# A change to a kernel

A Trainium2 kernel in raw Bass. Each change is traced through the code before it is run; then its result is given, and at the end why.

## The inputs

From the reference program:

~~~python
D_MODEL = 1024
BATCH = 1
SEQ = 1024
DEPTH = 1
DEC_BATCH = 8
DEC_SEQ = 1
PAST_LEN = 8192
PAGE_SIZE = 128
EPS = 1e-6
Q_BLOCK = 128
MLA_HEADS = 8
MLA_NOPE = 64
MLA_ROPE = 32
MLA_V = 64
Q_LORA = 256
KV_LORA = 128
ROPE_BASE = 10000.0
MLA_SCALE = (MLA_NOPE + MLA_ROPE) ** -0.5
DSA_HEADS = 8
DSA_HEAD_DIM = 64
DSA_SCALE = DSA_HEAD_DIM ** -0.5
IDX_HEADS = 8
IDX_DIM = 64
IDX_TOPK_MAX = 256
REL_BUCKETS = 32
REL_MAX_DIST = 128
N_EXPERTS = 64
TOP_K = 6
N_GROUPS = 8
TOPK_GROUPS = 4
D_EXPERT = 256
D_SHARED = 256
ROUTED_SCALE = 2.5
EXPERT_BLOCK = 128
MLA_OUT = MLA_HEADS * MLA_V
DSA_OUT = DSA_HEADS * DSA_HEAD_DIM
MIX_WIDTH = MLA_OUT + DSA_OUT
IN_SIZES = (Q_LORA, KV_LORA, MLA_ROPE, DSA_OUT, DSA_OUT, DSA_OUT, IDX_HEADS * IDX_DIM, IDX_DIM, IDX_HEADS)
D_IN = Q_LORA + KV_LORA + MLA_ROPE + 3 * DSA_OUT + IDX_HEADS * IDX_DIM + IDX_DIM + IDX_HEADS
kernel_name = 'hymba_mla_dsa_moe_adaln_step'
~~~

## The kernel

This version passes the check below. Parts that the changes do not touch are left out, as marked.

~~~python
import math
from contextlib import ExitStack
import numpy as np
import concourse.bass as bass
from concourse import mybir
F32 = mybir.dt.float32
I32 = mybir.dt.int32
U32 = mybir.dt.uint32
BF16 = mybir.dt.bfloat16
ALU = mybir.AluOpType
ACT = mybir.ActivationFunctionType
AX = mybir.AxisListType
RMAX = bass.bass_isa.ReduceOp.max
P = 128
D = 1024
KD = D // P
SEQ, NS, PAST, PAGE = 1024, 8, 8192, 128
NT = SEQ // P
# ... lines 19 to 21 left out
H, NOPE, ROPE, VD = 8, 64, 32, 64
# ... lines 23 to 28 left out
NE, TK, NG, TKG, DE = 64, 6, 8, 4, 256
# ... lines 30 to 34 left out
NC9 = NS + 1
# ... lines 36 to 44 left out
def shape_constants():
    c = {}
    i, j = np.arange(P)[:, None], np.arange(P)[None, :]
    c["ident"] = (i == j)
# ... lines 49 to 54 left out
    c["part"] = i
# ... lines 56 to 86 left out
    at, cols, n = {}, [], 0
    for k, v in c.items():
        at[k] = (n, v.shape[1])
# ... lines 90 to 92 left out
def rope_table():
    half = ROPE // 2
    inv = (np.float32(10000.0) ** (-np.arange(half, dtype=np.float32) / np.float32(half))).astype(np.float32)
# ... lines 96 to 99 left out
def build(nc, T):
    root = ExitStack()
    with root:
        sem_cache = {}
        def sem(name):
            if name not in sem_cache:
                sem_cache[name] = nc.alloc_semaphore(name)
            return sem_cache[name]
        stage_name = [""]
        def alloc(ctx):
            def sb(name, shape, dt=F32):
                return ctx.enter_context(nc.sbuf_tensor(stage_name[0] + name, shape, dt))
            def ps(name, dt=F32):
                return ctx.enter_context(nc.psum_tensor(stage_name[0] + name, [P, 512], dt))
            return sb, ps
        sb, _ = alloc(root)
        K = sb("K", [P, CONST.shape[1]])
        G = {"K": K, "c": lambda k: K[:, CONST_AT[k][0]:CONST_AT[k][0] + CONST_AT[k][1]]}
        for n in ("Aa", "Ba", "Af", "Bf"):
            G[n] = sb(n, [P, KD, NC9])
        G["lg"] = sb("lg", [P, NT + 1, NE])
        G["gate"] = sb("gate", [P, NT + 1, TK])
        G["slot"] = sb("slot", [P, NT + 1, 8], I32)
        G["expert"] = sb("expert", [3, P], I32)
        G["nblk"] = sb("nblk", [1, 2], I32)
        G["list"] = sb("list", [P, NBLK], I32)
        G["pages"] = sb("pages", [P, NS // 2], I32)
        G["pagef"] = sb("pagef", [P, NS // 2])
        G["SD"] = sb("SD", [P, NS // 2, PAGE + 1])
        G["thr"] = sb("sthr", [P, NS // 2])
        for st in (stage_ada, stage_in, stage_index, stage_prompt, stage_sample, stage_out, stage_dispatch, stage_routed,
                   stage_combine):
            stage_name[0] = st.__name__[6:] + "_"
            with ExitStack() as ctx:
                st(nc, T, G, sem, *alloc(ctx))
            nc.clear_and_free_semaphores(list(sem_cache.values()))
            nc.all_engine_barrier()
            sem_cache.clear()
def serial(eng, s):
    n = [0]
    def link(ins):
        n[0] += 1
        ins.then_inc(s, 1)
        eng.wait_ge(s, n[0])
# ... lines 144 to 162 stand in the diff
        def _(sp):
            sp.dma_start(K[:, :], T["const"]).then_inc(s_k, 16)
            sp.dma_start(cs[0:NS, :], T["c_sample"]).then_inc(s_c, 16)
# ... lines 166 to 183 stand in the diff
            pe.wait_ge(s_k, 16)
            pe.wait_ge(s_sc, 2)
            for k in range(KD):
                m = pe.transpose(pt[:, k * NC9:(k + 1) * NC9], sc[:, k * P:(k + 1) * P], c("ident")[0:NC9, 0:NC9])
# ... lines 188 to 211 stand in the diff
            dve.wait_ge(s_cT, 1)
# ... lines 213 to 222 stand in the diff
                link(dve.tensor_copy(G[b][:, :, :].rearrange("p k n -> p (k n)"), pg[:, 2 * j * n:(2 * j + 1) * n]))
                link(dve.tensor_tensor(G[a][:, :, :].rearrange("p k n -> p (k n)"),
                                       pg[:, (2 * j + 1) * n:(2 * j + 2) * n], one[:, :], ALU.add))
                link(dve.tensor_tensor(G[a][:, :, :], G[a][:, :, :],
                                       gT[:, j * KD:(j + 1) * KD].unsqueeze(2).to_broadcast([P, KD, NC9]), ALU.mult))
def tiles():
    return [(t, P if t < NT else NS) for t in range(NT + 1)]
def token_rows(prompt, sample, t):
    return prompt[t * P:(t + 1) * P, :] if t < NT else sample
def stage_in(nc, T, G, sem, sb, ps):
    c = G["c"]
    NTT = NT + 1
    R_ = [R for _, R in tiles()]
    Win = sb("Win", [P, KD, D_IN])
    x = sb("x", [P, D])
    xn = [sb(f"xn{i}", [P, D]) for i in range(2)]
    hT = [sb(f"hT{i}", [P, KD, P]) for i in range(2)]
    pr = [sb(f"pr{i}", [P, D_IN]) for i in range(3)]
    st, epst = sb("st", [P, 4, NTT]), sb("epst", [P, 1])
    Wq = sb("Wq", [P, 2, H * QK])
    Wkv = sb("Wkv", [P, H, NOPE + VD])
    gains = {n: sb("m_" + n, [P, w]) for n, w in (("g_q_lora", QL), ("g_kv_lora", KVL), ("g_mla_qn", NOPE), ("g_mla_qr", ROPE),
                                                  ("g_mla_kn", NOPE), ("g_mla_kr", ROPE), ("g_dsa_q", 64), ("g_dsa_k", 64))}
    cs = [sb(f"cs{i}", [P, ROPE]) for i in range(2)]
    ql, qlT, ckvT = sb("ql", [P, QL]), sb("qlT", [P, 2, P]), sb("ckvT", [P, P])
    ckv, krr, qkd, qm, km, vm, kir = ([sb(f"{n}{i}", sh) for i in range(2)] for n, sh in (
        ("ckv", [P, KVL]), ("krr", [P, ROPE]), ("qkd", [P, 1024]), ("qm", [P, H, QK]), ("km", [P, H, QK]), ("vm", [P, 512]),
        ("kir", [P, 2 * IDX])))
    tq = sb("tq", [P, 16, P])
    td = sb("td", [P, 13, P])
    sq = sb("sq", [P, 1024])
    r16 = sb("r16", [P, 3, 16])
    rt = sb("rt", [P, H, ROPE])
    pt = [ps("pt0"), ps("pt1")]
    pp = [ps("pp0"), ps("pp1")]
    pq, pk, pv = [ps("mq0"), ps("mq1")], ps("mk"), ps("mv")
    pA = pv
    cols = [(0, 512), (512, 1024), (1024, 1536), (1536, 2048), (2048, D_IN)]
    s_ss, s_rs, s_xn, s_t, s_h, s_p, s_e, s_eps, s_b, s_w2, s_v = (
        sem("in_" + n) for n in ("ss", "rstd", "xn", "t", "h", "p", "evac", "eps", "b", "weights", "v"))
    s_x, s_wc, s_cs = sem("in_x"), [sem(f"in_w{g}") for g in range(5)], [sem("in_cs0"), sem("in_cs1")]
    s_o, s_qT, s_ckT, s_q, s_root, s_rooted, s_rows, s_tT, s_te, s_rd, s_vc = (
        sem("mx_" + n) for n in ("o", "qT", "ckT", "q", "root", "rooted", "rows", "tT", "te", "stored", "vm"))
    NROOT = 7
    xp, xs = T["x_prompt"][0], T["x_sample"].rearrange("b s d -> (b s) d")
    with nc.Block() as block:
        @block.sync
        def _(sp):
# ... lines 271 to 277 left out
            for g, (a, b) in enumerate(cols):
# ... lines 279 to 285 left out
            for step in range(NTT + 2):
# ... lines 287 to 298 left out
                rs = slice(t * P, t * P + R)
# ... lines 300 to 320 left out
                ts = slice(t * P, t * P + R)
# ... lines 322 to 325 left out
                sp.sem_inc(s_rd, 1)
        @block.scalar
        def _(act):
# ... lines 329 to 357 left out
            for step in range(NTT + 2):
# ... lines 359 to 364 left out
                if t >= 0:
                    if t:
                        act.wait_ge(s_rd, t)
                    for b in range(8):
                        act.wait_ge(s_tT, 8 * t + b + 1)
                        if b < 4:
                            act.activation(tq[0:QK, 4 * b:4 * b + 4, :], pt[b % 2][0:QK, :].rearrange("p (a q) -> p a q", a=4),
                                           ACT.Copy).then_inc(s_te, 1)
                        else:
                            m = 4 if b < 7 else 1
                            act.activation(td[:, 4 * (b - 4):4 * (b - 4) + m, :], pt[b % 2][:, 0:m * P].rearrange("p (a q) -> p a q", a=m),
# ... lines 376 to 392 left out
        def _(pe):
            def turn_h(t):
# ... lines 395 to 402 left out
                for k in range(KD):
                    m = pe.transpose(pt[k // 4][:, (k % 4) * P:(k % 4) * P + R], xn[t % 2][0:R, k * P:(k + 1) * P],
                                     c("ident")[0:R, 0:R])
# ... lines 406 to 420 left out
            def turn_operands(t):
# ... lines 422 to 430 left out
                for b, srcs in enumerate(bank):
                    if 8 * t + b >= 2:
                        pe.wait_ge(s_te, 8 * t + b - 1)
                    for a, src in enumerate(srcs):
                        m = pe.transpose(pt[b % 2][0:src.shape[1], a * P:a * P + R], src, c("ident")[0:R, 0:R])
                    m.then_inc(s_tT, 1)
            def low_rank_turn(t):
# ... lines 438 to 440 left out
                I = c("ident")[0:R, 0:R]
# ... lines 442 to 473 left out
        def _(dve):
# ... lines 475 to 478 left out
            def link(ins):
                go(ins)
                dve.wait_ge(s_v, done[0])
            n = [0]
            def norm(parts, src, cnt, w, R):
# ... lines 484 to 489 left out
                link(dve.tensor_tensor(s3, src, r16[0:R, 2, 0:cnt].unsqueeze(2).to_broadcast([R, cnt, w]), ALU.mult))
                for dst, sl, gain in parts:
                    k = sl.stop - sl.start
                    go(dve.tensor_tensor(dst, s3[:, sl, :], gains[gain][0:R, :].unsqueeze(1).to_broadcast([R, k, w]), ALU.mult))
                dve.wait_ge(s_v, done[0])
            def rotate(dst, src, cnt, R, table):
                co = table[0:R, 0:16].unsqueeze(1).to_broadcast([R, cnt, 16])
                si = table[0:R, 16:32].unsqueeze(1).to_broadcast([R, cnt, 16])
                part = [sq[0:R, 256 * i:256 * i + cnt * 16].rearrange("p (c w) -> p c w", c=cnt) for i in range(4)]
                go(dve.tensor_tensor(part[0], src[:, :, 0:16], co, ALU.mult))
                go(dve.tensor_tensor(part[1], src[:, :, 16:32], si, ALU.mult))
                go(dve.tensor_tensor(part[2], src[:, :, 16:32], co, ALU.mult))
                link(dve.tensor_tensor(part[3], src[:, :, 0:16], si, ALU.mult))
                go(dve.tensor_tensor(dst[:, :, 0:16], part[0], part[1], ALU.subtract))
                link(dve.tensor_tensor(dst[:, :, 16:32], part[2], part[3], ALU.add))
# ... lines 505 to 508 left out
            def scale_h(t):
# ... lines 510 to 514 left out
                for k in range(KD):
                    src = pt[k // 4][:, (k % 4) * P:(k % 4) * P + R_[t]]
                    if t < NT:
                        dve.tensor_scalar(hT[t % 2][:, k, :], src, G["Aa"][:, k, NS:NC9], G["Ba"][:, k, NS:NC9],
                                          ALU.mult, ALU.add).then_inc(s_h, 1)
                    else:
                        dve.tensor_tensor(hT[t % 2][:, k, 0:NS], src, G["Aa"][:, k, 0:NS], ALU.mult).then_inc(s_b, 1)
                        dve.wait_ge(s_b, k + 1)
                        dve.tensor_tensor(hT[t % 2][:, k, 0:NS], hT[t % 2][:, k, 0:NS], G["Ba"][:, k, 0:NS],
                                          ALU.add).then_inc(s_h, 1)
            def mix(t):
# ... lines 526 to 530 left out
                u = lambda ap: ap.unsqueeze(1)
                v3 = lambda ap: ap.rearrange("p (h d) -> p h d", d=64)
                one = slice(0, 1)
                dve.wait_ge(s_e, 5 * t + 1)
                norm([(u(ql[0:R, :]), one, "g_q_lora")], u(p_[0:R, C_Q:C_Q + QL]), 1, QL, R)
                dve.sem_inc(s_qT, 1)
                norm([(u(ckv[k][0:R, :]), one, "g_kv_lora")], u(p_[0:R, C_KV:C_KV + KVL]), 1, KVL, R)
                dve.sem_inc(s_qT, 1)
                norm([(u(rt[0:R, 0, :]), one, "g_mla_kr")], u(p_[0:R, C_KR:C_KR + ROPE]), 1, ROPE, R)
# ... lines 540 to 544 left out
                dve.sem_inc(s_qT, 2)
                dve.wait_ge(s_e, 5 * t + 5)
                norm([(v3(qkd[k][0:R, 0:512]), slice(0, 8), "g_dsa_q"), (v3(qkd[k][0:R, 512:1024]), slice(8, 16), "g_dsa_k")],
# ... lines 548 to 554 left out
                norm([(qm[k][0:R, :, 0:NOPE], slice(0, 8), "g_mla_qn")], qm[k][0:R, :, 0:NOPE], 8, 64, R)
                norm([(rt[0:R, :, :], slice(0, 8), "g_mla_qr")], qm[k][0:R, :, NOPE:QK], 8, 32, R)
                rotate(qm[k][0:R, :, NOPE:QK], rt[0:R, :, :], 8, R, cs[k])
                norm([(km[k][0:R, :, 0:NOPE], slice(0, 8), "g_mla_kn")], km[k][0:R, :, 0:NOPE], 8, 64, R)
                link(dve.tensor_copy(km[k][0:R, :, NOPE:QK], u(krr[k][0:R, :]).to_broadcast([R, H, ROPE])))
                dve.sem_inc(s_rows, 1)
# ... lines 561 to 569 left out
def stage_prompt(nc, T, G, sem, sb, ps):
# ... lines 571 to 573 left out
    at = [sum(widths[FIRST:i]) for i in range(NT)]
# ... lines 575 to 593 left out
def index_and_select(nc, T, G, sem, sb, ps, kiT, U, bias, FIRST, widths, at, kmT, kdT, V):
# ... lines 595 to 608 left out
    pS = [[ps(f"iS{a}{b}") for b in range(2)] for a in range(2)]
    pB = [ps(f"iB{a}") for a in range(4)]
    pC = pS[0][0]
    s_k, s_wi, s_q, s_s, s_r, s_a, s_v, s_b, s_bd = (sem("ix_" + n) for n in ("k", "wi", "q", "s", "relu", "acc", "v", "bias", "biasd"))
    s_kv, s_rz, s_bit, s_c, s_p, s_bp = sem("ix_kv"), sem("ix_rz"), sem("ix_bit"), sem("ix_c"), sem("ix_p"), sem("ix_bp")
    per = NC + 5
    with nc.Block() as block:
        @block.sync
        def _(sp):
            sp.dma_start(kiT[:, :], T["tdT"][12, :, 0:SEQ]).then_inc(s_k, 16)
            sp.dma_start(wi[:, :, :], T["wi"][FIRST * P:SEQ, :].rearrange("(t p) h -> p t h", p=P)).then_inc(s_wi, 16)
            sp.wait_ge(s_rz, 2)
            for g in range(4):
                r = slice(NB_REL * g, NB_REL * (g + 1))
# ... lines 623 to 632 left out
            for g, name in enumerate(("vm", "vd")):
# ... lines 634 to 636 left out
        def _(pe):
            pe.wait_ge(s_k, 16)
# ... lines 639 to 641 left out
            for j in range(NSEL):
                pe.wait_ge(s_q, 16 * (j + 1))
                for h in range(H):
                    for m in range(n * EACH, min((n + 1) * EACH, 2 * P // 4)):
                        k = 4 * m
                        mm = pe.matmul(pB[k // 64][:, (k % 64) * H:(k % 64 + 4) * H], c("rel_onehot")[:, 255 - k:255 - k + P],
                                       rb[:, :, :].rearrange("p a h -> p (a h)"), start=True, stop=True)
                        if k == 2 * P - 4:
                            mm.then_inc(s_b, 1)
# ... lines 651 to 659 left out
            pe.wait_ge(s_c, 1)
# ... lines 661 to 679 left out
        def _(dve):
# ... lines 681 to 711 left out
            dve.sem_inc(s_c, 1)
# ... lines 713 to 727 left out
            dve.sem_inc(s_bit, 1)
# ... lines 729 to 764 left out
            dve.wait_ge(s_b, 1)
            for g in range(4):
                link(dve.tensor_copy(bias[:, :, 64 * g:64 * g + 64], pB[g][:, :].rearrange("p (k h) -> p h k", h=H)))
def attend(nc, T, G, sem, sb, ps, U, bias, FIRST, widths, at, kmT, kdT, V):
# ... lines 769 to 780 left out
    pS = [[ps(f"aS{a}{b}") for b in range(2)] for a in range(2)]
    pT = [ps("aT0"), ps("aT1")]
    pO = [ps("aO0"), ps("aO1")]
    names = ("S", "nm", "P", "T", "evd", "eva", "O", "on", "row", "mb", "st", "mx")
    s_S, s_nm, s_P, s_T, s_evd, s_eva, s_O, s_on, s_row, s_mb, s_st, s_mx = (sem("at_" + n) for n in names)
    s_q, s_out = [sem("at_q0"), sem("at_q1")], [sem("at_o0"), sem("at_o1")]
    items = [(i, g, h) for i in range(NT) for g in range(2) for h in range(H)]
    groups, gfirst = [], []
    for n, (i, g, h) in enumerate(items):
# ... lines 790 to 794 left out
    with nc.Block() as block:
        @block.sync
        def _(sp):
            def store(i):
                sp.wait_ge(s_on, 16 * (i + 1))
                sp.dma_start(T["omix"][i * P:(i + 1) * P, :], O[i % 2][:, :]).then_inc(s_out[i % 2], 16)
            for i in range(NT):
                if i >= 2:
                    sp.wait_ge(s_S, 16 * (i - 1))
                sl = slice(i * P, (i + 1) * P)
# ... lines 805 to 810 left out
            for s in s_out:
                sp.wait_ge(s, 16 * NT // 2)
        @block.gpsimd
        def _(pool):
# ... lines 815 to 817 left out
            for i in range(NT):
# ... lines 819 to 822 left out
                pool.tensor_tensor(mb[i % 2][:, :, 2 * P - w:2 * P], bias[:, :, 2 * P - w:2 * P],
                                   m.unsqueeze(1).to_broadcast([P, H, w]), ALU.add).then_inc(s_mb, 1)
        @block.tensor
        def _(pe):
# ... lines 827 to 840 left out
            def turn(n):
                pe.wait_ge(s_P, n + 1)
                for gi in range(gfirst[n], gfirst[n + 1]):
# ... lines 844 to 846 left out
                    for b in range(cnt):
                        m = pe.transpose(pT[gi % 2][:, b * P:(b + 1) * P], Pr[n % 2][:, (b0 + b) * P:(b0 + b + 1) * P], c("ident"))
# ... lines 849 to 896 left out
        def _(dve):
            dve.wait_ge(s_row, 2)
            nmx = [0]
            def scale_and_max(n):
# ... lines 901 to 909 left out
                for a, (z, e) in enumerate(parts):
# ... lines 911 to 924 left out
            def norm(n):
# ... lines 926 to 929 left out
                if g == 0 and h == 0 and i >= 2:
                    dve.wait_ge(s_out[i % 2], 16 * (i // 2))
# ... lines 932 to 941 left out
def scoped(nc):
    ctx = ExitStack()
    def sb(name, shape, dt=F32):
        return ctx.enter_context(nc.sbuf_tensor(name, shape, dt))
    def ps(name, w=512):
        return ctx.enter_context(nc.psum_tensor(name, [P, w], F32))
    return ctx, sb, ps
def stage_sample(nc, T, G, sem, sb, ps):
# ... lines 950 to 962 left out
def stage_index(nc, T, G, sem, sb, ps):
# ... lines 964 to 971 left out
    pT, pS, pq = [ps("dT0"), ps("dT1")], [ps("dS0"), ps("dS1")], ps("dq0")
    s_pg, s_q, s_w, s_pi, s_z, s_qt, s_qb, s_T, s_evd, s_eva, s_S, s_R, s_v, s_a = (
        sem("di_" + n) for n in ("pg", "q", "w", "pi", "z", "qt", "qb", "T", "evd", "eva", "S", "R", "v", "add"))
    s_k = [sem("di_k0"), sem("di_k1")]
# ... lines 976 to 980 left out
    with nc.Block() as block:
        @block.sync
        def _(sp):
# ... lines 984 to 987 left out
            for b in range(NS):
                sp.dma_start(WB[64 * (b % 2):64 * (b % 2) + 64, b // 2, :],
                             T["wi"][SEQ + b:SEQ + b + 1, :].to_broadcast([64, H])).then_inc(s_w, 16)
            sp.wait_ge(s_z, 1)
# ... lines 992 to 997 left out
        def _(pool):
# ... lines 999 to 1001 left out
            pool.sem_inc(s_z, 1)
            pool.wait_ge(s_pg, 16)
            for pr in range(NP2):
                if pr >= 2:
                    pool.wait_ge(s_T, 17 * (pr - 1))
                pool.indirect_dma_start(out=KI[pr % 2][:, 0:PAGE, :].rearrange("p s d -> p (s d)"), out_offset=None, in_=idx_pages,
                                        in_offset=bass.IndirectOffsetOnAxis(ap=pages[:, pr:pr + 1], axis=0)).then_inc(s_k[pr % 2], 16)
        @block.tensor
        def _(pe):
            pe.wait_ge(s_q, 32)
            for h in range(H):
                m = pe.transpose(pq[:, h * NS:(h + 1) * NS], qr[:, h, :, :].rearrange("b a d -> b (a d)"), c("ident")[0:NS, 0:NS])
            m.then_inc(s_qt, 1)
            def turn(u):
                pr, k = uses[u]
                if k == 0:
                    pe.wait_ge(s_k[pr % 2], 16 * (pr // 2 + 1))
# ... lines 1019 to 1021 left out
                for a in range(4 if k < 16 else 1):
                    s = 8 * k + 2 * a
                    src = KI[pr % 2][:, s:min(s + 2, PAGE + 1), :].rearrange("p s d -> p (s d)")
                    m = pe.transpose(pT[u % 2][0:src.shape[1], a * P:(a + 1) * P], src, c("ident"))
# ... lines 1026 to 1058 left out
        def _(act):
            for u, (pr, k) in enumerate(uses):
                if u % 2 == 0:
                    evac(act, u + 1)
                if k % 4 == 3 or k == 16:
# ... lines 1064 to 1068 left out
                    for half in range(2):
                        src = pS[b % 2][64 * half:64 * half + 64, 0:n * 32].rearrange("p (n q s h) -> p n q s h", q=2, s=2, h=H)
                        src = src[:, :, half, :, :] if k < 16 else src[:, :, half, 0:1, :]
                        m = 2 * n if k < 16 else 1
                        dst = RL[b % 2][64 * half:64 * half + 64, 0:m, :].rearrange("p (n s) h -> p n s h", n=n)
                        act.activation(dst, src, ACT.Relu, scale=IDX ** -0.5).then_inc(s_R, 1)
        @block.vector
        def _(dve):
# ... lines 1077 to 1080 left out
            dve.wait_ge(s_w, 16 * NS)
# ... lines 1082 to 1085 left out
            dve.sem_inc(s_qb, 1)
            evac(dve, 0)
            for u, (pr, k) in enumerate(uses):
                if u % 2:
                    evac(dve, u + 1)
                if k % 4 == 3 or k == 16:
# ... lines 1092 to 1095 left out
                    link(dve.tensor_tensor(r, r, WB[:, pr, :].unsqueeze(1).to_broadcast([P, m, H]), ALU.mult))
# ... lines 1097 to 1100 left out
def sample_mla(nc, T, G, sem, sb, ps, pagef):
# ... lines 1102 to 1127 left out
    M16, sums = sb("M16", [P, 2, H]), sb("sums", [P, 2, H])
# ... lines 1129 to 1133 left out
    pT, pN, pO = ps("eT0"), [ps("eN0"), ps("eN1")], ps("eO")
    pK = [ps("eK0", 1024), ps("eK1", 1024)]
    names = ("in", "idx", "v", "pp", "qt", "T", "ev", "KN", "sq", "red", "add", "z", "zi",
             "S", "fin", "mx", "am", "M", "ex", "pv", "on", "o2", "tm", "den", "g", "rr", "ot", "nc", "or")
    (s_in, s_idx, s_v, s_pp, s_qt, s_T, s_ev, s_KN, s_sq, s_red, s_add, s_z, s_zi,
# ... lines 1139 to 1153 left out
    per = len(uses) // NP2
# ... lines 1155 to 1162 left out
    with nc.Block() as block:
        @block.sync
        def _(sp):
# ... lines 1166 to 1171 left out
            sp.wait_ge(s_z, 1)
# ... lines 1173 to 1184 left out
        def _(pool):
# ... lines 1186 to 1190 left out
            pool.sem_inc(s_z, 1)
# ... lines 1192 to 1222 left out
        def _(pe):
            I8 = c("ident")[0:NS, 0:NS]
# ... lines 1225 to 1229 left out
            for h in range(H):
                m = pe.transpose(pK[h // 4][0:64, (h % 4) * P:(h % 4 + 1) * P], Wkv[:, h, 0:NOPE], c("ident"))
# ... lines 1232 to 1237 left out
            def turn(u):
# ... lines 1239 to 1248 left out
                for a in range(cnt):
# ... lines 1250 to 1253 left out
                    m = pe.transpose(pT[0:src.shape[1], a * P:(a + 1) * P], src, c("ident"))
# ... lines 1255 to 1281 left out
            def finish(pr, step):
# ... lines 1283 to 1291 left out
                elif step == 9:
                    pe.wait_ge(s_on, 2 * pr + 1)
                    pe.transpose(pO[:, 2 * P:2 * P + 16], o1[:, :], c("ident")[0:16, 0:16]).then_inc(s_ot, 1)
# ... lines 1295 to 1309 left out
        def _(act):
# ... lines 1311 to 1328 left out
            def exps(pr):
# ... lines 1330 to 1332 left out
                for a in range(2):
                    r = slice(64 * a, 64 * a + 64)
                    act.activation(P16[r, :, 8 * a:8 * a + 8], num_[pr % 2][r, :, :], ACT.Exp).then_inc(s_ex, 1)
            evac(0)
            for u, (pr, ch, k, cnt) in enumerate(uses):
# ... lines 1338 to 1352 left out
        def _(dve):
# ... lines 1354 to 1357 left out
            link(dve.tensor_scalar(idxf[:, :, :], pagef[:, :].unsqueeze(2).to_broadcast([P, NP2, 8]), 8.0, None, ALU.mult))
            link(dve.tensor_tensor(idx[:, :, :], idxf[:, :, :], c("iota")[:, 0:8].unsqueeze(1).to_broadcast([P, NP2, 8]), ALU.add))
            link(dve.tensor_copy(kidx[:, :], pagef[:, :]))
            dve.sem_inc(s_idx, 1)
            link(dve.tensor_tensor(qs[:, :, 0:NOPE], qs[:, :, 0:NOPE], gkn[:, :].unsqueeze(1).to_broadcast([NS, H, NOPE]), ALU.mult))
            dve.sem_inc(s_qt, 1)
# ... lines 1364 to 1366 left out
            for a in range(4):
                r = slice(32 * a, 32 * a + 32)
# ... lines 1369 to 1371 left out
            dve.sem_inc(s_qt, 1)
# ... lines 1373 to 1378 left out
            dve.sem_inc(s_qt, 1)
            def score(cg):
                pr, ch = divmod(cg, 9)
                n = 16 if ch < 8 else 1
                sl = slice(16 * ch, 16 * ch + n)
# ... lines 1384 to 1387 left out
                for a in range(2):
                    r = slice(64 * a, 64 * a + 64)
# ... lines 1390 to 1393 left out
                for a in range(2):
                    r = slice(64 * a, 64 * a + 64)
# ... lines 1396 to 1398 left out
                dve.sem_inc(s_add, 1)
            def finish(pr, step):
                num = num_[pr % 2]
                if step == 2:
# ... lines 1403 to 1407 left out
                    dve.sem_inc(s_am, 1)
                elif step == 4:
                    dve.wait_ge(s_M, pr + 1)
                    for a in range(2):
                        r = slice(64 * a, 64 * a + 64)
                        m = dve.tensor_tensor(num[r, :, :], num[r, :, :], M16[r, a, :].unsqueeze(1).to_broadcast([64, NSL, H]), ALU.subtract)
# ... lines 1414 to 1417 left out
                elif step == 6:
# ... lines 1419 to 1421 left out
                    for a in range(2):
                        r = slice(64 * a, 64 * a + 64)
                        link(dve.tensor_reduce(sums[r, a, :], P16[r, :, 8 * a:8 * a + 8].rearrange("p s h -> p h s"), AX.X, ALU.add))
                    dve.sem_inc(s_mx, 1)
# ... lines 1426 to 1433 left out
            for u, (pr, ch, k, cnt) in enumerate(uses):
# ... lines 1435 to 1454 left out
def sample_select(nc, T, G, sem, sb, ps, pagef, SD, gpos, grow, qb, kb, vb, rel):
# ... lines 1456 to 1466 left out
    key, row = sb("zkey", [P, NSL]), sb("zrow", [P, NSL])
# ... lines 1468 to 1470 left out
    pC, pL, pG = ps("zC"), ps("zL"), ps("zG")
    s_b, s_v, s_c, s_p, s_ab, s_l, s_lc, s_o, s_i, s_t = (sem("dz_" + n) for n in ("b", "v", "c", "p", "ab", "l", "lc", "o", "i", "t"))
    with nc.Block() as block:
        @block.tensor
        def _(pe):
            def total(n, w):
                pe.wait_ge(s_c, n + 1)
# ... lines 1478 to 1488 left out
            pe.transpose(pG[:, 0:16], ld[0][:, :], c("ident")[0:16, 0:16])
            pe.transpose(pG[:, 16:32], ld[1][:, :], c("ident")[0:16, 0:16]).then_inc(s_t, 1)
        @block.sync
        def _(sp):
            kf, vf = T["o9"].rearrange("l b s h d -> (l b s) (h d)"), T["o10"].rearrange("l b s h d -> (l b s) (h d)")
            for src, dst in ((T["qd"][SEQ:NTOK, :], qb), (kf, kb), (vf, vb)):
                for b in range(NS):
                    sp.dma_start(dst[:, b, :], src[b:b + 1, :].to_broadcast([P, 512])).then_inc(s_b, 16)
            sp.dma_start(rel[:, :, :].rearrange("p k h -> p (k h)"),
                         T["rel_bias"].rearrange("(o k) h -> o (k h)", o=1).to_broadcast([P, NB_REL * H])).then_inc(s_b, 16)
            sp.wait_ge(s_lc, 1)
            for a, n in enumerate(("dpos", "drow")):
                sp.dma_start(T[n].rearrange("n a b -> a n b"), lst[:, :, 16 * a:16 * a + 16]).then_inc(s_o, 16)
            sp.wait_ge(s_o, 32)
            for a, n in enumerate(("dpos", "drow")):
                sp.dma_start(ld[a][:, :], T[n].rearrange("n (s h a) b -> (n s h) (a b)", s=2, h=2)).then_inc(s_i, 16)
            sp.wait_ge(s_b, 16 * 25)
        @block.vector
        def _(dve):
# ... lines 1508 to 1514 left out
            dve.sem_inc(s_c, 1)
# ... lines 1516 to 1521 left out
            dve.sem_inc(s_c, 1)
# ... lines 1523 to 1531 left out
            dve.sem_inc(s_c, 1)
# ... lines 1533 to 1546 left out
            for pr in range(NP2):
                A, B = A_[pr % 2], B_[pr % 2]
# ... lines 1549 to 1553 left out
                link(dve.tensor_tensor(A[:, :, :], hi[:, pr, :].unsqueeze(2).to_broadcast([P, NSL, 32]),
                                       c("iota")[:, 0:32].unsqueeze(1).to_broadcast([P, NSL, 32]), ALU.is_equal))
                link(dve.tensor_tensor(B[:, :, 0, :], lo[:, pr, :].unsqueeze(2).to_broadcast([P, NSL, 16]),
                                       c("iota")[:, 0:16].unsqueeze(1).to_broadcast([P, NSL, 16]), ALU.is_equal))
                link(dve.tensor_tensor(B[:, :, 1, :], B[:, :, 0, :], row[:, :].unsqueeze(2).to_broadcast([P, NSL, 16]), ALU.mult))
                link(dve.tensor_scalar(row[:, :], c("page_of").to_broadcast([P, NSL]), float(PAGE), None, ALU.mult))
                link(dve.tensor_tensor(row[:, :], row[:, :], key[:, :], ALU.add))
                link(dve.tensor_tensor(B[:, :, 0, :], B[:, :, 0, :], row[:, :].unsqueeze(2).to_broadcast([P, NSL, 16]), ALU.mult))
                dve.sem_inc(s_ab, 1)
# ... lines 1563 to 1568 left out
def sample_dsa(nc, T, G, sem, sb, ps, gpos, grow, qb, kb, vb, rel):
# ... lines 1570 to 1582 left out
    pO, pD, pR = [ps("yO0"), ps("yO1")], ps("yD"), ps("yR")
    s_vv, s_v, s_m, s_M, s_p, s_e, s_o, s_n, s_r, s_c, s_st, s_dn = (
# ... lines 1585 to 1588 left out
    with nc.Block() as block:
        @block.sync
        def _(sp):
            sp.wait_ge(s_c, 1)
# ... lines 1593 to 1609 left out
        def _(dve):
# ... lines 1611 to 1616 left out
            link(dve.tensor_tensor(M[:, :, :], dist[:, :].unsqueeze(2).to_broadcast([P, 16, n]),
                                   c("rel_from").unsqueeze(1).to_broadcast([P, 16, n]), ALU.is_ge))
            for h in range(H):
                link(dve.tensor_tensor(M2[:, :, :], M[:, :, :], rd[:, :, h].unsqueeze(1).to_broadcast([P, 16, n]), ALU.mult))
                link(dve.tensor_reduce(mx[:, :, h], M2[:, :, :], AX.X, ALU.add))
            link(dve.tensor_tensor(mx[:, :, :], mx[:, :, :], rel[:, 0, :].unsqueeze(1).to_broadcast([P, 16, H]), ALU.add))
# ... lines 1623 to 1633 left out
            dve.sem_inc(s_m, 1)
# ... lines 1635 to 1638 left out
            link(dve.tensor_tensor(s4, s4, mh[:, :, :].unsqueeze(2).to_broadcast([P, NS, 2, H]), ALU.subtract))
            dve.sem_inc(s_m, 1)
# ... lines 1641 to 1643 left out
            dve.sem_inc(s_p, 1)
# ... lines 1645 to 1653 left out
            dve.tensor_copy(orow[:, :], pR[0:NS, :]).then_inc(s_c, 1)
# ... lines 1655 to 1677 left out
def stage_out(nc, T, G, sem, sb, ps):
# ... lines 1679 to 1681 left out
    mod = {n: (sb("r_" + n, [P, D]), sb("rs_" + n, [NS, D])) for n in ("ga", "sf", "cf")}
# ... lines 1683 to 1693 left out
    s_m, s_mt, s_mte, s_y, s_x1, s_ss, s_rt, s_h, s_ht, s_hte, s_r, s_lg, s_v, s_z = (sem("ou_" + n) for n in names)
    s_in, s_xi, s_st = [sem("ou_i0"), sem("ou_i1")], [sem("ou_xi0"), sem("ou_xi1")], [sem("ou_s0"), sem("ou_s1")]
    s_w = [sem("ou_w0"), sem("ou_w1")]
    xp, xs = T["x_prompt"][0], T["x_sample"].rearrange("b s d -> (b s) d")
    with nc.Block() as block:
        @block.sync
        def _(sp):
            def constants():
                for j, n in ((2, "ga"), (3, "sf"), (4, "cf")):
                    sp.dma_start(mod[n][0][:, :], T["mod"][NS:NC9, j * D:(j + 1) * D].to_broadcast([P, D])).then_inc(s_m, 16)
                    sp.dma_start(mod[n][1][:, :], T["mod"][0:NS, j * D:(j + 1) * D]).then_inc(s_m, 16)
                sp.dma_start(gf[:, :], T["g_ffn_norm"].to_broadcast([P, D])).then_inc(s_m, 16)
                sp.dma_start(Wr[:, :, :], T["w_router"][0].rearrange("(k p) n -> p k n", p=P)).then_inc(s_m, 16)
            for t, R in tiles():
# ... lines 1708 to 1710 left out
                if t == 0:
                    for n in range(2):
                        sp.dma_start(Wo[:, :, n * 512:(n + 1) * 512], T["w_out"][0, :, n * 512:(n + 1) * 512]
                                     .rearrange("(k p) n -> p k n", p=P)).then_inc(s_w[n], 16)
# ... lines 1715 to 1732 left out
        def _(pe):
# ... lines 1734 to 1741 left out
            def out(t, R):
# ... lines 1743 to 1745 left out
                for n in range(2):
                    if t == 0:
                        pe.wait_ge(s_w[n], 16)
# ... lines 1749 to 1774 left out
        def _(act):
# ... lines 1776 to 1787 left out
            act.wait_ge(s_z, 1)
# ... lines 1789 to 1802 left out
        def _(dve):
            link = serial(dve, s_v)
            link(dve.memset(epst[:, :], EPS))
            dve.sem_inc(s_z, 1)
            link(dve.memset(lg[:, :, :], 0.0))
            dve.wait_ge(s_m, 128)
            A = mod["cf"]
            for a, R in ((0, P), (1, NS)):
                link(dve.scalar_tensor_tensor(out=A[a][0:R, :], in0=A[a][0:R, :], scalar=1.0, in1=gf[0:R, :], op0=ALU.add, op1=ALU.mult))
            for t, R in tiles():
# ... lines 1813 to 1831 left out
                dve.tensor_tensor(h2[t % 2][0:R, :], h2[t % 2][0:R, :], mod["sf"][a][0:R, :], ALU.add).then_inc(s_h, 1)
            dve.wait_ge(s_r, NT + 1)
            dve.tensor_copy(lg[0:NS, NT, :], pR[0:NS, 0:NE]).then_inc(s_lg, 1)
def stage_dispatch(nc, T, G, sem, sb, ps):
    c, lg = G["c"], G["lg"]
    NTT = NT + 1
# ... lines 1838 to 1842 left out
    top, need, sums = sb("gtop", [P, NTT, 8]), sb("gneed", [P, NTT]), sb("gsum", [P, NTT])
# ... lines 1844 to 1847 left out
    slot, part = sb("gslot", [P, NTT, 8], I32), sb("gpart", [P, NTT, 8], I32)
    A = [sb(f"gA{i}", [P, TK, P]) for i in range(NTT)]
    B = [sb(f"gB{i}", [P, TK, NBLK]) for i in range(NTT)]
    pA, pC, pZ = (ps(f"g{n}") for n in "ACZ")
    pB, pD, pE, pL = pZ[:, 0:64], pZ[:, 64:128], pZ[:, 128:256], pZ[:, 256:256 + NBLK]
    WG, WD = sb("hWG", [P, KD, 2 * DE]), sb("hWD", [P, 2, D])
    X, Y = [sb(f"hX{i}", [P, D]) for i in range(2)], [sb(f"hY{i}", [P, D]) for i in range(2)]
    XT, AT = [sb(f"hXT{i}", [P, KD, P]) for i in range(2)], [sb(f"hAT{i}", [P, 2, P]) for i in range(2)]
# ... lines 1856 to 1862 left out
    W = NTT * NE
    f = lambda a: a[:, :, :].rearrange("p t e -> p (t e)")
    with nc.Block() as block:
# ... lines 1866 to 1932 left out
        def _(pe):
            def turn_x(m, n):
# ... lines 1935 to 1940 left out
                for k in range(4):
                    mm = pe.transpose(pX[:, k * P:(k + 1) * P], X[m % 2][:, (4 * n + k) * P:(4 * n + k + 1) * P], c("ident"))
                mm.then_inc(s_hxt, 1)
            def gate_up(m, n):
# ... lines 1945 to 1952 left out
                for k in range(4 * n, 4 * n + 4):
                    mm = pe.matmul(pG[:, :], XT[m % 2][:, k, :], WG[:, k, :], start=(k == 0), stop=(k == KD - 1))
                if n:
                    mm.then_inc(s_hgu, 1)
            def turn_a(m):
# ... lines 1958 to 1960 left out
                for k in range(2):
                    mm = pe.transpose(pH[:, k * P:(k + 1) * P], av[m % 2][:, k * P:(k + 1) * P], c("ident"))
                mm.then_inc(s_hat, 1)
            def down(m):
# ... lines 1965 to 1967 left out
                for n in range(2):
                    if m:
                        pe.wait_ge(s_hye, 2 * (m - 1) + n + 1)
                    for k in range(2):
                        mm = pe.matmul(pY[n][:, :], AT[m % 2][:, k, :], WD[:, k, n * 512:(n + 1) * 512], start=(k == 0), stop=(k == 1))
                    mm.then_inc(s_hy, 1)
            def counts():
                pe.wait_ge(s_sel, 1)
                for w, (p0, p1) in (("ones", (pA[:, :], pB)), ("before", (pC[:, :], pD))):
                    pe.matmul(p0, c(w), f(SEL)[:, 0:512], start=True, stop=True)
                    mm = pe.matmul(p1, c(w), f(SEL)[:, 512:W], start=True, stop=True)
                mm.then_inc(s_cnt, 1)
            def lists():
                pe.wait_ge(s_eb, 1)
                pe.transpose(pE[0:3, :], eb[:, :], c("ident"))
                for t in range(NTT):
                    pe.wait_ge(s_AB, t + 1)
                    for k in range(TK):
                        mm = pe.matmul(pL, A[t][:, k, :], B[t][:, k, :], start=(t == 0 and k == 0), stop=(t == NT and k == TK - 1))
                mm.then_inc(s_lt, 1)
# ... lines 1988 to 2003 left out
        def _(dve):
# ... lines 2005 to 2045 left out
            dve.sem_inc(s_sel, 1)
# ... lines 2047 to 2064 left out
            link(dve.tensor_scalar(S1[:, 0, :], be[:, :], c("part"), 0.0, ALU.is_le, ALU.add, accum_out=eb[:, 0:1]))
# ... lines 2066 to 2070 left out
            dve.sem_inc(s_eb, 1)
# ... lines 2072 to 2104 left out
def stage_routed(nc, T, G, sem, sb, ps):
    c, pre, n_pairs = G["c"], "ex_", NBLK // 2
    GU0, Y0, XT0 = 4, 7, 7
    WG = [sb(f"{pre}WG{i}", [P, KD, 2 * DE]) for i in range(4)]
    WD = [sb(f"{pre}WD{i}", [P, 2, D]) for i in range(4)]
    X = [sb(f"{pre}X{i}", [P, D]) for i in range(4)]
    XT = [sb(f"{pre}XT{i}", [P, KD, P]) for i in range(2)]
    sg = [sb(f"{pre}sg{i}", [P, DE]) for i in range(2)]
    av = [sb(f"{pre}av{i}", [P, DE]) for i in range(2)]
    AT = [sb(f"{pre}AT{i}", [P, 2, P]) for i in range(2)]
# ... lines 2115 to 2118 left out
    s_ix, s_xt, s_xe, s_gu, s_sg, s_a1, s_a, s_at, s_ate, s_y, s_ye, s_k = (sem(pre + n) for n in names)
    s_w, s_wd, s_x = ([sem(f"{pre}{n}{i}") for i in range(4)] for n in ("w", "wd", "x"))
    s_st = [sem(f"{pre}st{i}") for i in range(2)]
    s_z, s_zd = sem(pre + "z"), sem(pre + "zd")
# ... lines 2123 to 2130 left out
    with nc.Block() as block:
        @block.sync
        def _(sp):
            def weights(i, q):
                for u in range(2):
# ... lines 2136 to 2138 left out
                    sp.dma_start(WG[b][:, :, :], T["w_e_gu"][0, bass.ds(e, 1)].rearrange("a (k p) n -> p (a k) n", p=P)).then_inc(s_w[b], 16)
# ... lines 2140 to 2142 left out
            sp.wait_ge(s_z, 1)
            with sp.Fori(0, n_pairs // 2) as i:
# ... lines 2145 to 2147 left out
                for q in range(2):
                    with sp.If((n_pairs - 1 - q - i * 2) * 2 >= used):
                        sp.dma_start(out.rearrange("(q u p) d -> q p u d", u=2, p=P)[bass.ds(n_pairs - 1 - q - i * 2, 1)]
                                     .rearrange("a p u d -> p (a u) d"),
                                     zero[:, :].unsqueeze(1).to_broadcast([P, 2, D])).then_inc(s_zd, 16)
                        sp.wait_ge(s_zd, (i * 2 + q) * 16 + 16)
                        sp.sem_inc(s_z, 1)
        @block.gpsimd
        def _(pool):
            def gather(i, q):
                for u in range(2):
# ... lines 2159 to 2162 left out
                    pool.sem_inc(s_k, 1)
# ... lines 2164 to 2167 left out
        def _(pe):
            for s, start in ((s_xt, XT0), (s_gu, GU0), (s_at, 1), (s_y, Y0)):
                pe.sem_inc(s, start)
            def pair(i, q):
# ... lines 2172 to 2179 left out
                def gate_up(u, n):
                    w = 2 * q + u
                    if n == 0:
                        pe.wait_ge(s_w[w], i * 16 + 16)
# ... lines 2184 to 2220 left out
        def _(act):
            act.sem_inc(s_ye, 2)
            act.sem_inc(s_ate, 1)
# ... lines 2224 to 2254 left out
        def _(dve):
            dve.sem_inc(s_xe, 2)
            dve.sem_inc(s_a1, 1)
            dve.sem_inc(s_a, 1)
            dve.memset(zero[:, :], 0.0).then_inc(s_z, 1)
# ... lines 2260 to 2273 left out
    with nc.Block() as block:
        @block.sync
        def _(sp):
# ... lines 2277 to 2279 left out
            sp.sem_inc(s_z, 1)
def stage_combine(nc, T, G, sem, sb, ps):
# ... lines 2282 to 2288 left out
    with nc.Block() as block:
        @block.sync
        def _(sp):
            sp.dma_start(gf[:, :], T["mod"][NS:NC9, 5 * D:6 * D].to_broadcast([P, D])).then_inc(s_m, 16)
            sp.dma_start(gfs[:, :], T["mod"][0:NS, 5 * D:6 * D]).then_inc(s_m, 16)
# ... lines 2294 to 2340 left out
    arrays, T = {}, {}
# ... lines 2342 to 2344 left out
        T[name] = nc.dram_tensor(f"in_{name}", a.shape, mybir.dt.from_np(a.dtype), kind="ExternalInput").ap()
# ... lines 2346 to 2350 left out
        T[name] = nc.dram_tensor(f"s_{name}", shape, F32).ap()
# ... lines 2352 to 2356 left out
~~~

## The check

Each version is built for the chip and then run in the instruction-level simulator with its race detector on. The run must end, and the outputs must be finite and agree with the reference within bounds. A version can fail by a data race, a semaphore race, a deadlock, NaN or inf, wrong values, a read of memory that it has not written, or a refusal by the build. The simulator fills memory that was never written with NaN and refuses most reads of bytes that still belong to an earlier tile.

## Change 1, to the kernel above

~~~diff
--- before.py
+++ after.py
@@ -144,19 +144,20 @@
     return link
 def stage_ada(nc, T, G, sem, sb, ps):
     K, c = G["K"], G["c"]
-    NCH = 6 * D // 512
+    NB3 = 6 * D // 2048
+    NW = 4
     cs = sb("cs", [NC9, D])
     sc = sb("sc", [NC9, D])
     cT = sb("cT", [P, KD, NC9])
-    W = [sb(f"Wada{i}", [P, KD, 512]) for i in range(3)]
-    mod = sb("mod", [NC9, 6 * D])
-    badd = sb("badd", [NC9, 6 * D])
+    W = [sb(f"Wada{i}", [P, 6 * D]) for i in range(NW)]
+    mod = sb("mod", [P, NB3, 512])
+    badd = sb("badd", [P, NB3, 512])
     gr = sb("gr", [2 * KD, P])
     gT = sb("gT", [P, 2 * KD])
     one = sb("one", [P, KD * NC9])
-    pt, pg, pm = ps("pt"), ps("pg"), [ps("pm0"), ps("pm1")]
-    s_k, s_c, s_w = sem("ada_const"), sem("ada_c"), [sem(f"ada_w{i}") for i in range(3)]
-    s_sc, s_cT, s_cTs, s_mm, s_mod, s_out = (sem("ada_" + n) for n in ("silu", "cT", "cTs", "mm", "mod", "out"))
+    pt, pg, pm = ps("pt"), ps("pg"), [ps(f"pm{i}") for i in range(NB3)]
+    s_k, s_c, s_w, s_b = sem("ada_const"), sem("ada_c"), [sem(f"ada_w{i}") for i in range(NW)], sem("ada_b")
+    s_sc, s_cT, s_cTs, s_mm, s_mod, s_out, s_z = (sem("ada_" + n) for n in ("silu", "cT", "cTs", "mm", "mod", "out", "z"))
     s_tr, s_gt, s_v = sem("ada_tr"), sem("ada_gt"), sem("ada_v")
     with nc.Block() as block:
         @block.sync
@@ -166,18 +167,25 @@
             sp.dma_start(cs[NS:NC9, :], T["c_prompt"]).then_inc(s_c, 16)
             sp.dma_start(gr[0:KD, :], T["g_attn_norm"][0].rearrange("(k p) -> k p", p=P)).then_inc(s_c, 16)
             sp.dma_start(gr[KD:2 * KD, :], T["g_ffn_norm"][0].rearrange("(k p) -> k p", p=P)).then_inc(s_c, 16)
-            sp.dma_start(badd[:, :], T["b_ada"].to_broadcast([NC9, 6 * D])).then_inc(s_c, 16)
-            for g in range(NCH):
-                if g >= 3:
-                    sp.wait_ge(s_mm, g - 2)
-                sp.dma_start(W[g % 3][:, :, :], T["w_ada"][0, :, 512 * g:512 * g + 512]
-                             .rearrange("(k p) n -> p k n", p=P)).then_inc(s_w[g % 3], 16)
-            sp.wait_ge(s_mod, NCH)
-            sp.dma_start(T["mod"], mod[:, :]).then_inc(s_out, 16)
-            sp.wait_ge(s_out, 16)
+            for k in range(KD):
+                if k >= NW:
+                    sp.wait_ge(s_mm, k - NW + 1)
+                sp.dma_start(W[k % NW][:, :], T["w_ada"][0, k * P:(k + 1) * P, :]).then_inc(s_w[k % NW], 16)
+                if k == 0:
+                    sp.wait_ge(s_z, 1)
+                    for j in range(4):
+                        for b in range(NB3):
+                            a = 2048 * b + 512 * j
+                            sp.dma_start(badd[32 * j:32 * j + NC9, b, :], T["b_ada"][:, a:a + 512].to_broadcast([NC9, 512])).then_inc(s_b, 16)
+            for b in range(NB3):
+                sp.wait_ge(s_mod, b + 1)
+                for j in range(4):
+                    a = 2048 * b + 512 * j
+                    sp.dma_start(T["mod"][:, a:a + 512], mod[32 * j:32 * j + NC9, b, :]).then_inc(s_out, 16)
+            sp.wait_ge(s_out, 16 * 4 * NB3)
         @block.scalar
         def _(act):
-            act.wait_ge(s_c, 80)
+            act.wait_ge(s_c, 64)
             act.activation(sc[:, :], cs[:, :], ACT.Sigmoid).then_inc(s_sc, 1)
         @block.tensor
         def _(pe):
@@ -188,24 +196,30 @@
             m.then_inc(s_cT, 1)
             pe.transpose(pg[:, 0:2 * KD], gr[:, :], c("ident")[0:2 * KD, 0:2 * KD]).then_inc(s_gt, 1)
             pe.wait_ge(s_cTs, 1)
-            for g in range(NCH):
-                pe.wait_ge(s_w[g % 3], 16 * (g // 3 + 1))
-                if g >= 2:
-                    pe.wait_ge(s_mod, g - 1)
-                for k in range(KD):
-                    m = pe.matmul(pm[g % 2][0:NC9, :], cT[:, k, :], W[g % 3][:, k, :], start=(k == 0), stop=(k == KD - 1))
+            pe.wait_ge(s_z, 1)
+            for k in range(KD):
+                pe.wait_ge(s_w[k % NW], 16 * (k // NW + 1))
+                for b in range(NB3):
+                    for j in range(4):
+                        a = 2048 * b + 512 * j
+                        m = pe.matmul(pm[b][32 * j:32 * j + NC9, :], cT[:, k, :], W[k % NW][:, a:a + 512], start=(k == 0), stop=(k == KD - 1))
                 m.then_inc(s_mm, 1)
-            pe.wait_ge(s_mod, NCH)
+            pe.wait_ge(s_mod, NB3)
             pe.wait_ge(s_gt, 2)
-            for j, part in enumerate((0, 1, 3, 4)):
+            for i, part in enumerate((0, 1, 3, 4)):
                 for k in range(KD):
                     a = part * D + k * P
-                    m = pe.transpose(pg[:, (j * KD + k) * NC9:(j * KD + k + 1) * NC9], mod[:, a:a + P],
-                                     c("ident")[0:NC9, 0:NC9])
+                    b, j, z = a // 2048, a % 2048 // 512, a % 512
+                    r = slice(32 * j, 32 * j + NC9)
+                    m = pe.transpose(pg[:, (i * KD + k) * NC9:(i * KD + k + 1) * NC9], mod[r, b, z:z + P], c("ident")[r, r])
             m.then_inc(s_tr, 1)
         @block.vector
         def _(dve):
             link = serial(dve, s_v)
+            link(dve.memset(badd[:, :, :], 0.0))
+            for b in range(NB3):
+                link(dve.memset(pm[b][:, :], 0.0))
+            dve.sem_inc(s_z, 1)
             dve.wait_ge(s_sc, 1)
             dve.tensor_tensor(sc[:, :], sc[:, :], cs[:, :], ALU.mult).then_inc(s_sc, 1)
             link(dve.memset(one[:, :], 1.0))
@@ -213,10 +227,10 @@
             dve.tensor_copy(cT[:, :, :].rearrange("p k n -> p (k n)"), pt[:, 0:KD * NC9]).then_inc(s_cTs, 1)
             dve.wait_ge(s_gt, 1)
             dve.tensor_copy(gT[:, :], pg[:, 0:2 * KD]).then_inc(s_gt, 1)
-            for g in range(NCH):
-                dve.wait_ge(s_mm, g + 1)
-                dve.tensor_tensor(mod[:, 512 * g:512 * g + 512], pm[g % 2][0:NC9, :],
-                                  badd[:, 512 * g:512 * g + 512], ALU.add).then_inc(s_mod, 1)
+            dve.wait_ge(s_b, 16 * 4 * NB3)
+            dve.wait_ge(s_mm, KD)
+            for b in range(NB3):
+                dve.tensor_tensor(mod[:, b, :], pm[b][:, :], badd[:, b, :], ALU.add).then_inc(s_mod, 1)
             dve.wait_ge(s_tr, 1)
             for j, (a, b) in enumerate((("Aa", "Ba"), ("Af", "Bf"))):
                 n = KD * NC9
~~~

### Trace

1. The diff, hunk by hunk.
   - Declarations: `NB3 = 6*1024//2048 = 3`, `NW = 4`. `W` becomes 4 × [128, 6144]. `mod` and `badd` become [128, 3, 512]. `pm` has 3 banks. `s_b` and `s_z` are new.
   - Sync: the bias leaves `s_c`. Weights come by k-slab. Twelve bias DMAs go to `badd` and twelve stores leave `mod`.
   - Scalar: the `s_c` threshold changes from 80 to 64.
   - Tensor: the loop is k, b, j, with outputs at partitions 32j. The `mod` transposes now read from partitions 32j.
   - Vector: memsets of `badd` and of three `pm` banks, then `s_z`; later three adds over 128 partitions.

2. Space. `W` is 4 × 24576 = 98304 B per partition, against 3 × 16384 = 49152 before. `mod` and `badd` shrink from 24576 to 6144 B each. The net growth is 49152 − 36864 = 12288 B. The total includes `K`, whose width is left out, so it cannot be formed. The printed stage buffers reach about 120 KiB against roughly 208 KiB usable. PSUM holds `pt`, `pg` and three `pm`: 5 of 8 banks.

3. Is 64 the right count for `s_c`? The DMAs left on it are `cs[0:NS]`, `cs[NS:NC9]`, `gr[0:KD]` and `gr[KD:2*KD]`: 4 × 16 = 64. The Sigmoid therefore waits for everything. The `gr` transpose on PE follows `s_sc` 2, which follows that Sigmoid, so `gr` has also landed.

4. Weight slots.
   - At k=0 to 3, SP loads W[0..3] without a wait on `s_mm`; PE waits `16 * (k // 4 + 1) = 16`.
   - At k=4, SP waits `s_mm` ≥ 1. That is incremented on the last of the 12 matmuls of k=0, so the readers of W[0] have finished, and PE has already passed its wait for 16 on `s_w[0]`.
   - At k=7, SP waits `s_mm` ≥ 4 and reloads W[3]; PE waits 32.
   - No two DMAs are in flight on one weight semaphore, so its 16-counts cannot mix.

5. Can SP and DVE hold each other? SP waits for `s_z` after the first weight DMA. DVE reaches `dve.sem_inc(s_z, 1)` after four linked memsets that need nothing from another engine. Each link waits for its own completion, so the sequencer increment comes after the data. PE takes the same wait before the first matmul, so the memsets of `pm` are ordered before PE writes those banks. No cycle appears.

6. Bias. The memset covers all of `badd`; the twelve DMAs then overwrite rows 32j to 32j+8.
   - First (j=0, b=0): columns 0:512 to `badd[0:9, 0, :]`. Last (j=3, b=2): a = 4096+1536 = 5632, columns 5632:6144 to rows 96 to 104.
   - The old line broadcast `b_ada` to [9, 6144], so a [1, 512] slice broadcasts to [9, 512].
   - DVE waits 16·4·3 = 192, the full count of twelve DMAs. Nothing waits for an intermediate value.

7. Matmul operands. `pm[b][32*j:32*j+9, :]` has 9 rows by 512 fp32, exactly one bank wide. The lhsT is `cT[:, k, :]`, [128, 9], and the rhs is [128, 512]. Output starts are 0, 32, 64 and 96, the column tile positions the Trainium skill allows (TensorE page). All rows of the array are contracted, so these are column tiles in one row tile.

8. Does `start=True` for j=1 clear the partial sum of j=0 in the same bank? By the PSUM page of the Trainium skill, a first matmul clears one bank over only the 32-partition quadrants it writes. Each j owns a quadrant, so twelve interleaved groups use twelve separate regions. At k=0 each starts, at k=1 to 6 each adds, and at k=7 each stops. The sums remain intact.

9. Does the full-height add read unwritten rows? `pm[b][:, :]` includes rows 9 to 31 of every quadrant. These were memset to 0.0; start clears bits, not data. `badd` is zero there too, so `mod` gets finite zeros. DVE waits `s_mm` ≥ 8, after every matmul. One input is PSUM and one SBUF, which VectorE accepts. Each slab `mod[:, b, :]` is fully written before any read of it.

10. Stores. After `s_mod` reaches b+1, four DMAs write `T["mod"][:, a:a+512]` from rows 32j to 32j+8; the map a = 2048b + 512j matches both bias and weights. The final wait is 192 for twelve stores, so later stages see the data.

11. Transpose indexing, `b, j, z = a // 2048, a % 2048 // 512, a % 512`.
   - i=0, k=0: b=0, j=0, z=0. k=4: a=512, j=1, z=0.
   - i=1, k=0: a=1024, j=2. i=2, k=0: a=3072, b=1, j=2.
   - i=3, k=7: a = 4096+896 = 4992, b=2, j=1, z=384, ending at 512.
   - `c("ident")[r, r]` is the 9×9 diagonal block on the same partitions as the source, so each is a proper identity. Outputs are [128, 9] in `pg`, up to column 288, the layout that the unchanged reads of `pg` use.
   - PE waits `s_mod` 3 for `mod` and `s_gt` 2 for the earlier copy out of `pg`.

12. Do these transposes collide in PSUM? The row tile runs 0, 1, 2, 3, 2, 3, 0, 1 over the 32 transposes, changing after every four, and all write 128 partitions of the one bank `pg`. The PSUM page of the Trainium skill warns that TensorE writes from different row tiles to one bank × quadrant can collide at four or more columns; here there are nine. That is a real hazard for silicon and no semaphore separates the seven changes. For the check, however, the writes go to disjoint columns, come from one engine, and matmuls start and complete in program order; nothing between them depends on another's data. Whether its race detector models concurrent row tiles is not printed. This point remains open as a risk, not a demonstrated failure.

13. Other bank pairings. DVE copying `pg` to `gT` overlaps PE writing `pm`: different banks. DVE's memsets of `pm` are complete before PE writes `pt`: PE waits `s_sc` 2, which DVE raises after them. The later reads of `pg` follow `s_tr`, which rides on the last transpose. `s_mod` and `s_mm` each have one incrementing engine.

14. Weighing. Counts, slots, quadrants, addresses and zero fill all close. The riskiest access is the row-tiled transpose sequence into `pg`; program order on PE, disjoint columns and `m.then_inc(s_tr, 1)` on the last one cover the data, while the bank warning leaves doubt. Failing that, a bank conflict would be the first fault. The likelier forecast is that the run ends with correct values.

Verdict before the run: it passes the check (chance of passing: 66 in 100).

### Result

The version failed with a data race.

~~~text
PsumBankConflict: PSUM bank conflict (core 0): PE WRITE(ada_pg) and the earlier PE WRITE(ada_pg) both use PSUM bank 1, partitions 0-31, and nothing orders them: the earlier instruction is PE instruction #109 and engine PE is only synchronized with PE instructions through #105. PSUM collision: two Tensor Engine matmuls from different row tiles (stationary operands at SBUF partitions 0 and 32, tiling mode 32x128) write the same PSUM bank quadrant (partitions 0-127 and 0-127) without ordering. The PE array runs different row tiles of one tiling mode concurrently; on trn2 this is NRT error 1004 (PSUM_COLLISION) at 4 or more fp32 columns per matmul and silently wrong sums at 1-2 columns.
Prior Instruction I-226 :  PE Matmult out=[dt.float32@ada_pg_set+27:[[512, 128], [1, 9]]] in=[dt.float32@K_set:[[2167, 9], [1, 9]], dt.float32@ada_mod_set+384:[[1536, 9], [1, 128]]] start_tensor_calc=True stop_tensor_calc=True is_transpose=True tile_size=(32, 128) tile_position=(0, 0) 
Current Instruction I-227 :  PE Matmult out=[dt.float32@ada_pg_set+36:[[512, 128], [1, 9]]] in=[dt.float32@K_set+69376:[[2167, 9], [1, 9]], dt.float32@ada_mod_set+49152:[[1536, 9], [1, 128]]] start_tensor_calc=True stop_tensor_calc=True is_transpose=True tile_size=(32, 128) tile_position=(32, 0) 
~~~

## Trying a fix

Step 12 found this fault. The earlier write I-226 (PE #109, column 27, tile_position (0, 0)) and the current I-227 (column 36, tile_position (32, 0)) are its first row-tile change, k=3 to k=4 of i=0; PE is synchronized only through #105. All seven changes need a completion wait.

~~~diff
--- before.py
+++ after.py
@@ -212,6 +212,9 @@
                     b, j, z = a // 2048, a % 2048 // 512, a % 512
                     r = slice(32 * j, 32 * j + NC9)
+                    if k % 4 == 0 and i + k > 0:
+                        pe.wait_ge(s_tr, 2 * i + k // 4)
                     m = pe.transpose(pg[:, (i * KD + k) * NC9:(i * KD + k + 1) * NC9], mod[r, b, z:z + P], c("ident")[r, r])
-            m.then_inc(s_tr, 1)
+                    if k % 4 == 3:
+                        m.then_inc(s_tr, 1)
         @block.vector
         def _(dve):
@@ -232,5 +235,5 @@
             for b in range(NB3):
                 dve.tensor_tensor(mod[:, b, :], pm[b][:, :], badd[:, b, :], ALU.add).then_inc(s_mod, 1)
-            dve.wait_ge(s_tr, 1)
+            dve.wait_ge(s_tr, 8)
             for j, (a, b) in enumerate((("Aa", "Ba"), ("Af", "Bf"))):
                 n = KD * NC9
~~~

Each group of four transposes shares one row tile; its last increments s_tr, and PE waits for counts 1 to 7 before the next groups. The eighth increment releases DVE, whose threshold becomes 8, so it reads pg complete. Later increments follow each wait, so no semaphore race appears, and no space is added. The remaining risk is a fault after this point, such as a wrong value in mod, which the traced addresses make unlikely. Chance of passing: 90 in 100.

The patched version passed the check.

The run confirms that completion waits at the seven row-tile changes, with the DVE threshold of 8, satisfy the check; the patched version was not run on a chip. The patch cures the fault: each wait holds the next row tile's writes until the previous four transposes have finished. It gives up only the overlap between those groups and keeps the rest of the change. No other printed transpose or matmul of this stage needs the same mend.

## Why change 1 failed

The deciding rule is on the Trainium skill's PSUM page: TensorE writes from different row tiles of one tiling mode into one bank quadrant need ordering, since such row tiles run concurrently. Before the change, `mod[:, a:a + P]` always started at partition 0, so every transpose used one row tile.

A chip would be harmed: the message and the PSUM page both give an error for writes this wide.

The trace in hindsight. Step 12 found the exact place, with the row-tile sequence and the column count, then set it aside because "the writes go to disjoint columns, come from one engine, and matmuls start and complete in program order". The PSUM page states the row-tile case as an exception for one engine, and its collision is per bank × quadrant, so disjoint columns do not help. Step 12 was right that the text does not print whether the detector models row tiles; its error was to weigh that doubt towards a pass, with a chip rule broken and no wait in the code. Step 14 repeated the error by letting `m.then_inc(s_tr, 1)` close it; on the last transpose alone that orders only the later DVE read.

Step 7's column tiles raised no reported conflict, and the patched version, which keeps them, passed. Step 2's "about 120 KiB" is fair for the printed stage buffers, which sum to 119936 B (117 KiB); the total with the persistent buffers was not formable, as it said, and no space fault arose.

To carry over. When the SBUF operands of matmuls or transposes cover only part of the 128 rows and start at different partitions, check whether instructions from different row tiles of one tiling mode write the same PSUM bank quadrant with no completion wait or explicit drain between them; disjoint columns and the one engine's program order do not order them.
